# A change to a kernel

A Trainium2 kernel in raw Bass. Each change is traced through the code before it is run; then its result is given, and at the end why.

## The inputs

From the reference program:

~~~python
D_MODEL = 1024
BATCH = 1
SEQ = 256
DEPTH = 2
MLSTM_HEADS = 4
MLSTM_QK_DIM = 128
MLSTM_V_DIM = 256
MLSTM_CHUNK = 64
CONV_K = 4
SB_HEADS = 16
SB_HEAD_DIM = D_MODEL // SB_HEADS
Q_BLOCK = 128
N_EXPERTS = 64
TOP_K = 8
N_GROUPS = 8
TOPK_GROUPS = 4
EXPERT_FF = 128
SHARED_FF = 256
ROUTED_SCALE = 2.5
EPS = 1e-6
MLSTM_QK = MLSTM_HEADS * MLSTM_QK_DIM
MLSTM_V = MLSTM_HEADS * MLSTM_V_DIM
SB_WIDTH = SB_HEADS * SB_HEAD_DIM
IN_WIDTH = 2 * MLSTM_QK + 2 * MLSTM_V + 2 * MLSTM_HEADS + 3 * SB_WIDTH + 2 * D_MODEL
kernel_name = 'hybrid_mlstm_stickbreak_moe'
_drawn_inputs = setup_inputs
def setup_inputs(seed: int = 0) -> dict:
    key = jax.random.key(seed)
    ks = jax.random.split(key, 24)
    nrm = lambda k, shape, sc: jax.random.normal(k, shape, jnp.float32) * sc
    E, F, FS = N_EXPERTS, EXPERT_FF, SHARED_FF
    return {
        'x': nrm(ks[0], (BATCH, SEQ, D_MODEL), 1.0),
        'c': nrm(ks[1], (BATCH, D_MODEL), 1.0),
        'ada_w': nrm(ks[2], (DEPTH, D_MODEL, 6 * D_MODEL), 0.5 * D_MODEL ** -0.5),
        'ada_b': nrm(ks[3], (DEPTH, 6 * D_MODEL), 0.02),
        'norm1_w': 1.0 + nrm(ks[4], (DEPTH, D_MODEL), 0.05),
        'w_in': nrm(ks[5], (DEPTH, D_MODEL, IN_WIDTH), D_MODEL ** -0.5),
        'conv_w': nrm(ks[6], (DEPTH, CONV_K, 2 * MLSTM_QK), CONV_K ** -0.5),
        'conv_b': nrm(ks[7], (DEPTH, 2 * MLSTM_QK), 0.02),
        'm_igate_b': nrm(ks[8], (DEPTH, MLSTM_HEADS), 0.1),
        'm_fgate_b': 3.0 + nrm(ks[9], (DEPTH, MLSTM_HEADS), 0.5),
        'm_norm_w': 1.0 + nrm(ks[10], (DEPTH, MLSTM_V), 0.05),
        'w_proj_a': nrm(ks[11], (DEPTH, MLSTM_V, D_MODEL), MLSTM_V ** -0.5),
        'w_proj_b': nrm(ks[12], (DEPTH, SB_WIDTH, D_MODEL), SB_WIDTH ** -0.5),
        'w_out': nrm(ks[13], (DEPTH, D_MODEL, D_MODEL), D_MODEL ** -0.5),
        'norm2_w': 1.0 + nrm(ks[14], (DEPTH, D_MODEL), 0.05),
        'router_w': nrm(ks[15], (DEPTH, D_MODEL, E), D_MODEL ** -0.5),
        'router_b': nrm(ks[16], (DEPTH, E), 0.01),
        'w_gate': nrm(ks[17], (DEPTH, E, D_MODEL, F), D_MODEL ** -0.5),
        'w_up': nrm(ks[18], (DEPTH, E, D_MODEL, F), D_MODEL ** -0.5),
        'w_down': nrm(ks[19], (DEPTH, E, F, D_MODEL), F ** -0.5),
        'sh_gate': nrm(ks[20], (DEPTH, D_MODEL, FS), D_MODEL ** -0.5),
        'sh_up': nrm(ks[21], (DEPTH, D_MODEL, FS), D_MODEL ** -0.5),
        'sh_down': nrm(ks[22], (DEPTH, FS, D_MODEL), FS ** -0.5),
        'final_norm_w': 1.0 + nrm(ks[23], (D_MODEL,), 0.05),
    }
def setup_inputs(seed=0):
    import zlib
    import numpy as np
    out = dict(_drawn_inputs(seed))
    spreads = {}
    factors = {'conv_b': 4.56, 'm_igate_b': 64.0}
    for name, (base, spread) in spreads.items():
        noise = np.random.default_rng([zlib.crc32(name.encode()), seed]).standard_normal(out[name].shape)
        drawn = base * np.exp(spread * noise) if base else spread * noise
        out[name] = __import__('jax').numpy.asarray(drawn.astype(out[name].dtype))
    for name, factor in factors.items():
        out[name] = (out[name] * factor).astype(out[name].dtype)
    return out
~~~

## The kernel

This version passes the check below. Parts that the changes do not touch are left out, as marked.

~~~python
from contextlib import ExitStack
import concourse.bass as bass
from concourse import mybir
F32 = mybir.dt.float32
F32R = mybir.dt.float32r
ALU = mybir.AluOpType
ACT = mybir.ActivationFunctionType
AX = mybir.AxisListType
P = 128
EPS = 1e-6
ROUTED_SCALE = 2.5
TOP_K, TOPK_GROUPS, N_GROUPS = 8, 4, 8
RING = 4
AHEAD = RING - 1
MASKED = -1e30
# ... lines 16 to 23 stand in the diff
def hold(eng, sem):
    eng.sem_inc(sem, 1)
class Steps:
    def __init__(self, eng, sem, per_layer):
        self.eng, self.sem, self.per_layer = eng, sem, per_layer
        self.base, self.k = 0, 0
    def at(self, base):
        self.base, self.k = base, 0
    def count(self, ins):
        self.k += 1
        ins.then_inc(self.sem, 1)
    def wait_for(self, k):
        self.eng.wait_ge(self.sem, self.base + k)
    def link(self, ins):
        self.count(ins)
        self.wait_for(self.k)
def trunk(nc, x, c, ada_w, ada_b, norm1_w, w_in, conv_w, conv_b, m_igate_b, m_fgate_b, m_norm_w,
          w_proj_a, w_proj_b, w_out, norm2_w, router_w, router_b, w_gate, w_up, w_down,
          sh_gate, sh_up, sh_down, final_norm_w, gates_dram, out):
    _, T, D = x.shape
    L = ada_w.shape[0]
    TB, KB = T // P, D // P
    E, FF = w_gate.shape[1], w_gate.shape[3]
    H = m_igate_b.shape[1]
    QK = conv_w.shape[2] // (2 * H)
    V = w_proj_a.shape[1] // H
# ... lines 50 to 57 left out
    PAIRS_IT, SB_U = 4, 16
# ... lines 59 to 61 left out
    EXP_IT = 4
# ... lines 63 to 70 left out
    with ExitStack() as ctx:
        def sb(name, shape, dt=F32):
            return ctx.enter_context(nc.sbuf_tensor(name, shape, dt))
        def sem(name):
            return ctx.enter_context(nc.semaphore(name))
        PS = ctx.enter_context(nc.psum_tensor("PS", [P, 8, 512], F32))
# ... lines 77 to 80 left out
        ada_acc = sb("ada_acc", [P, 2 * D])
        x_sb = sb("x_sb", [P, TB, D])
        h_hi = sb("h_hi", [P, KB, T], F32R)
        h_lo = sb("h_lo", [P, KB, T], F32R)
        hm_hi = sb("hm_hi", [P, KB, T], F32R)
        hm_lo = sb("hm_lo", [P, KB, T], F32R)
        hs_hi = sb("hs_hi", [P, KB, T], F32R)
# ... lines 88 to 98 stand in the diff
        sp_hi = sb("sp_hi", [P, 2, CAUSAL], F32R)
        sp_lo = sb("sp_lo", [P, 2, CAUSAL], F32R)
# ... lines 101 to 114 left out
        sig = sb("sig", [P, 2, T])
# ... lines 116 to 118 left out
        gate_b = M_sb
        ident = sb("ident", [P, P])
# ... lines 121 to 125 left out
        zeros_r = sb("zeros_r", [P, P], F32R)
        head_sel = sb("head_sel", [H, H, P])
        cond = sb("cond", [P, KB])
        c_sb = sb("c_sb", [P, 2, KB])
# ... lines 130 to 134 left out
        ab = sb("ab", [P, 2, 2, KB])
# ... lines 136 to 138 left out
        st = sb("st", [P, 8, 2])
# ... lines 140 to 142 left out
        rep = sb("rep", [P, TB, E])
        gts = sb("gts", [P, TB, E])
        m8 = sb("m8", [P, TB, N_GROUPS, 8])
        gp = sb("gp", [P, TB, 16])
        gr = sb("gr", [P, TB, 16])
# ... lines 148 to 154 stand in the diff
        r_i, r_f, r_b, r_m, r_t, r_e = rows
        w_s0, w_s1 = M_sb, att[:].rearrange("p a b -> p (a b)")[:, 0:H * P].rearrange("p (h t) -> p h t", h=H)
        S_f, S_hi, S_lo = sp[:, 0, :], sp_hi[:, 0, :], sp_lo[:, 0, :]
        hmn = zt[:, :, 0:V]
# ... lines 159 to 165 left out
        c_loaded = sem("c_loaded")
# ... lines 167 to 170 left out
        ada_zero = sem("ada_zero")
        ada0_loaded = [sem(f"ada0_loaded{i}") for i in range(3)]
        ada0_used = sem("ada0_used")
        adan_loaded = sem("adan_loaded")
        adan_used = sem("adan_used")
# ... lines 176 to 184 stand in the diff
        par_ready = sem("par_ready")
        acc_ready = sem("acc_ready")
        ada_red = sem("ada_red")
        ab_ready = sem("ab_ready")
        row_a = sem("row_a")
        row_v = sem("row_v")
# ... lines 191 to 235 left out
        bank_done = sem("bank_done")
        mix_added = sem("mix_added")
        rt_ready = sem("rt_ready")
        sc_turned = sem("sc_turned")
# ... lines 240 to 245 stand in the diff
        hid_full = sem("hid_full")
        hidhi_ready = sem("hidhi_ready")
        hid_ready = sem("hid_ready")
        out_ready = sem("out_ready")
        stored = sem("stored")
        dve_step = sem("dve_step")
        pool_held, pe_held, dve_held = sem("pool_held"), sem("pe_held"), sem("dve_held")
        EV = E + 2
        ND = STEPS
# ... lines 255 to 264 stand in the diff
                sp_e.dma_start(raw[:, i % RING, 0:width].rearrange("p (k n) -> p k n", n=src.shape[-1]),
                               src).then_inc(raw_loaded[i % RING], 16)
            def cols(w, l, col, n=P, k0=0, nk=KB):
                v = w[ds(l), :, ds(col, n)].rearrange("o (p k) n -> (o p) k n", k=KB)
# ... lines 269 to 272 left out
            for k in range(KB):
                if k >= 3:
                    sp_e.wait_ge(ada0_used, k - 2)
                sp_e.dma_start(ada0_raw[k % 3], ada_w[0:1, :, 0:2 * D].rearrange("o (p k) n -> (o p) k n", k=KB)[:, k, :]
                               ).then_inc(ada0_loaded[k % 3], 16)
            with sp_e.Fori(0, L) as l:
                g = l * GL
                load(cols(w_in, l, MI, 2 * H), g, 0, 2 * H * KB)
                with sp_e.Fori(0, NPAIR // PAIRS_IT) as it:
                    gi = g + g_sb + it * (SB_U // RING)
                    col = it * (PAIRS_IT * P)
# ... lines 284 to 321 left out
                with sp_e.Fori(0, E // EXP_IT - 1) as it:
                    for n in range(EXP_IT):
                        expert_units(it * EXP_IT + (n + 1), g + g_moe + it * 3, 3 * (n + 1),
                                     expert_out(l, it * EXP_IT + n))
                for n in range(EXP_IT - 1):
                    e = E - EXP_IT + 1 + n
                    expert_units(e, g + g_moe + (E // EXP_IT - 1) * 3, 3 * (n + 1), expert_out(l, e - 1))
                load(cols(sh_gate, l, P), g + g_post, 0)
# ... lines 330 to 342 stand in the diff
                ins.then_inc(consts, 1)
                pool.wait_ge(consts, ks[0])
            step(nc.gpsimd.memset(ones[:], 1.0))
            step(nc.gpsimd.memset(ident[:], 0.0))
            step(nc.gpsimd.affine_select(out=ident[:], in_=ident[:], compare_op=ALU.not_equal, fill=1.0,
                                         base=0, pattern=[[-1, P]], channel_multiplier=1))
# ... lines 349 to 352 left out
            step(nc.gpsimd.affine_select(out=f, in_=f, compare_op=ALU.is_gt, fill=MASKED,
                                         base=0, pattern=[[1, P]], channel_multiplier=-1))
# ... lines 355 to 357 left out
            step(nc.gpsimd.affine_select(out=f, in_=f, compare_op=ALU.is_ge, fill=0.0,
                                         base=0, pattern=[[-1, P]], channel_multiplier=1))
            step(nc.gpsimd.tensor_copy(negtri[:], f))
            step(nc.gpsimd.memset(head_sel[:], 0.0))
            step(nc.gpsimd.affine_select(out=head_sel[:], in_=head_sel[:], compare_op=ALU.not_equal, fill=1.0,
                                         base=0, pattern=[[-1, H], [0, P]], channel_multiplier=1))
# ... lines 364 to 366 left out
            def conditioning(l, part):
                pool.wait_ge(ada_red, l * 3 + part)
                hold(pool, pool_held)
                nc.gpsimd.memset(ada_acc[:], 0.0).then_inc(ada_zero, 1)
                pool.wait_ge(ada_zero, l * 3 + part)
                hold(pool, pool_held)
                with pool.Fori(0, KB // 2) as it:
# ... lines 374 to 386 left out
                    for j in range(2):
                        pool.wait_ge(ada_scaled, l * 16 + n * 2 + (j + 1))
                        pool.wait_ge(ada_summed, n * 2 + (j + 2))
                        hold(pool, pool_held)
                        nc.gpsimd.tensor_tensor(ada_acc[:], ada_acc[:], ada_raw[:, j, :], ALU.add).then_inc(ada_summed, 1)
                pool.wait_ge(ada_summed, l * 16 + (8 * part + 2))
# ... lines 393 to 400 stand in the diff
                load_small(par_rows[0:NT * KB, :], conv_w[ds(l)].rearrange("o t (b p) -> (o t b) p", p=P))
                load_small(par_rows[NT * KB:NT * KB + KB, :], conv_b[ds(l), :].rearrange("o (b p) -> (o b) p", p=P))
# ... lines 403 to 409 left out
                load_small(gbias[:, 1:2], m_fgate_b[ds(l), :].rearrange("o h -> h o"))
# ... lines 411 to 416 stand in the diff
                    nc.gpsimd.memset(w.bitcast(F32), 0.0).then_inc(q_zeroed, 1)
                pool.dma_start(g2_sb[:], ada_b[ds(l), 5 * D:6 * D].to_broadcast([P, D])).then_inc(g2_loaded, 16)
                conditioning(l, 1)
                pool.wait_ge(w_ready, l * (2 * H) + 2 * H)
                hold(pool, pool_held)
                for w in (w_s0[:, :, 0:P], w_s1):
# ... lines 423 to 446 stand in the diff
                        nl = nc.s_assert_within(l + 1, 0, L - 1,
                                                skip_runtime_bounds_check_because="l < L - 1 in this branch")
                        pool.dma_start(ada_raw[:, 0, 0:D],
                                       ada_w[ds(nl), :, ds(half * D, D)].rearrange(
                                           "o (p k) n -> (o p) k n", k=KB)[:, ds(k), :]).then_inc(adan_loaded, 16)
                        pool.wait_ge(adan_loaded, (l * 16 + it + 1) * 16)
                        hold(pool, pool_held)
                        nc.gpsimd.tensor_tensor(ada_raw[:, 0, 0:D], ada_raw[:, 0, 0:D],
                                                cond[:, ds(k)].to_broadcast([P, D]), ALU.mult).then_inc(ada_scaled, 1)
                        pool.wait_ge(ada_scaled, l * 32 + it + 17)
# ... lines 457 to 462 stand in the diff
        @block.scalar
        def _(act):
            act.wait_ge(c_loaded, 16)
            nc.scalar.activation(c_sb[:, 1, :], c_sb[:, 0, :], ACT.Sigmoid).then_inc(sig_ready, 1)
            def split(g, i, width=1024):
                act.wait_ge(unit_used, g * RING + i + 1)
                act.wait_ge(raw_loaded[i % RING], (g + i // RING + 1) * 16)
                nc.scalar.activation(w_hi[:, i % RING, 0:width], raw[:, i % RING, 0:width], ACT.Copy
                                     ).then_inc(hi_ready, 1)
            def used(g, i):
                act.wait_ge(unit_used, g * RING + (i + 1 + RING))
            def norm_in(order, whole):
# ... lines 475 to 494 stand in the diff
                nc.scalar.activation(r_t, r_t, ACT.Exp, scale=-1.0).then_inc(row_a, 1)
                act.wait_ge(row_a, l * 3 + 1)
                nc.scalar.activation(r_t, r_t, ACT.Ln, bias=1.0).then_inc(row_a, 1)
                act.wait_ge(row_v, l * 3 + 4)
                nc.scalar.activation(r_e, r_e, ACT.Exp, scale=-1.0).then_inc(row_a, 1)
                with act.Fori(0, NPAIR // PAIRS_IT) as it:
                    gi = g + g_sb + it * (SB_U // RING)
                    pr = l * NPAIR + it * PAIRS_IT
                    def att_part(n):
# ... lines 504 to 506 left out
                        nc.scalar.activation(att_hi[:], att[:], ACT.Copy).then_inc(atthi_ready, 1)
                    def av_part(n, jj):
                        act.wait_ge(av_done, n + 1)
                        for a in range(2):
                            q = slice(a * DH, (a + 1) * DH)
                            nc.scalar.activation(hs_hi[q, ds(jj), :],
                                                 PS[q, 3:4, a * T:(a + 1) * T], ACT.Copy).then_inc(hshi_ready, 1)
                    def ga_part(i, jj, bank=2):
                        split(gi, i + AHEAD)
                        used(gi, i)
                        nc.scalar.activation(ga_sb[:, ds(jj), :], PS[:, bank:bank + 1, 0:T], ACT.Copy).then_inc(g_evac, 1)
# ... lines 518 to 554 left out
                for h in range(H):
                    nc.scalar.activation(w_s1[:, h, :], M_sb[:, h, P:T], ACT.Exp, bias=ucol[:, 1, h:h + 1],
                                         scale=-1.0).then_inc(w_ready, 1)
                act.wait_ge(w_ready, l * (2 * H) + H)
                for h in range(H):
                    nc.scalar.activation(w_s0[:, h, :], M_sb[:, h, :], ACT.Exp, bias=ucol[:, 0, h:h + 1],
                                         scale=-1.0).then_inc(w_ready, 1)
                with act.Fori(0, H) as it:
# ... lines 563 to 587 left out
                    for t in range(TB):
                        nc.scalar.activation(hmn[:, t, :], PS[:, 4 + t, 0:V], ACT.Square, scale=st[:, 2, t:t + 1],
                                             accum_out=st[:, 3, t:t + 1]).then_inc(sq_ready, 1)
                    split(gi, 8 + AHEAD)
                    used(gi, 8)
                    nc.scalar.activation(gb_sb[:, ds(it * 2, 2), :], PS[:, 7, :].rearrange("p (a t) -> p a t", t=T),
                                         ACT.Copy).then_inc(g_evac, 1)
                    act.wait_ge(hmf_ready, n + 1)
                    nc.scalar.activation(hm_hi[:, ds(it * 2, 2), :], conv[:], ACT.Copy).then_inc(hmhi_ready, 1)
                with act.Fori(0, KB // 2) as it:
                    gi = g + g_pj + it * (PJ_U // RING)
                    for b in range(2):
# ... lines 600 to 608 left out
                        nc.scalar.activation(h_hi[:, ds(it * 2 + b), :], y1.rearrange("p (a t) -> p a t", a=1),
                                             ACT.Copy).then_inc(yhi_ready, 1)
                for i in range(8):
# ... lines 612 to 618 stand in the diff
                split(g + g_out, 10 + AHEAD)
                def hidden(n, par, gi, i):
                    used(gi, i)
                    nc.scalar.activation(sig[:, par, :], PS[:, 6 + par, 0:T], ACT.Silu).then_inc(silu_ready, 1)
                    act.wait_ge(hid_full, n + 4)
# ... lines 624 to 629 stand in the diff
                        split(gi, 3 * e + AHEAD)
                        split(gi, 3 * e + 1 + AHEAD)
                        hidden(l * EV + it * EXP_IT + (e + 1), e % 2, gi, 3 * e + 1)
# ... lines 633 to 637 left out
        def _(dve):
            steps = Steps(dve, dve_step, ND)
            link = steps.link
            v = nc.vector
            dve.sem_inc(lo_ready, RING)
            dve.sem_inc(s_ready, 1)
            dve.sem_inc(yf_ready, 2)
# ... lines 645 to 657 stand in the diff
                v.scalar_tensor_tensor(ada_acc[:], ada0_raw[k % 3], cond[:, k:k + 1], ada_acc[:], ALU.mult, ALU.add
                                       ).then_inc(ada0_used, 1)
                dve.wait_ge(ada0_used, k + 1)
            dve.sem_inc(adan_used, 1)
            def split(g, i, width=1024):
                dve.wait_ge(hi_ready, g * RING + i + 1)
                s = i % RING
                v.tensor_tensor(w_lo[:, s, 0:width], raw[:, s, 0:width], w_hi[:, s, 0:width].bitcast(F32),
# ... lines 666 to 699 stand in the diff
                                    h_hi[:, 2 * b:2 * b + 2, :].bitcast(F32), ALU.subtract).then_inc(h_ready, 1)
                full(0)
                for b in range(1, 4):
                    full(b)
                    low(b - 1)
                low(3)
            def factor(which, cols):
# ... lines 707 to 725 stand in the diff
                link(v.tensor_scalar(r_f, PS[0:H, 4, T:2 * T], gbias[:, 1:2], None, ALU.add))
                link(v.tensor_scalar(r_b, r_f, -1.0, None, ALU.mult))
                v.tensor_tensor(r_t, r_f, r_b, ALU.max).then_inc(row_v, 1)
# ... lines 729 to 734 left out
                v.tensor_tensor(r_e, r_b, r_f, ALU.add).then_inc(row_v, 1)
# ... lines 736 to 738 left out
                ins.then_inc(row_v, 1)
                n_head = steps.k
                with dve.Fori(0, NPAIR // PAIRS_IT) as it:
                    gi = g + g_sb + it * (SB_U // RING)
                    pr = l * NPAIR + it * PAIRS_IT
                    def att_part(n):
                        dve.wait_ge(atthi_ready, n + 1)
                        v.tensor_tensor(att_lo[:], att[:], att_hi[:].bitcast(F32), ALU.subtract).then_inc(attlo_ready, 1)
# ... lines 747 to 798 left out
                with dve.Fori(0, H) as it:
# ... lines 800 to 809 left out
                    for j in range(NT):
                        for a in range(2):
# ... lines 812 to 814 left out
                            else:
                                steps.wait_for(base_conv + 2 * j - 1 + a)
# ... lines 817 to 826 left out
                    v.tensor_tensor(conv[:, 1, :], conv[:, 1, :], sig[:, 1, :], ALU.mult).then_inc(qkf_ready, 1)
                    dve.wait_ge(qkhi_ready, l * (NPAIR + H) + it + (NPAIR + 1))
                    v.tensor_tensor(qk_lo[:], conv[:], qk_hi[:].bitcast(F32), ALU.subtract).then_inc(qk_ready, 1)
                    dve.wait_ge(vhi_ready, l * NVAL + it + (NPAIR // 2 + 1))
# ... lines 831 to 837 stand in the diff
                                    ALU.mult)
                    v.tensor_tensor(S_f[:, T:CAUSAL], PS[:, 3, T:CAUSAL],
# ... lines 840 to 847 stand in the diff
                    link(v.tensor_scalar(st[:, 4, :], den, -1.0, None, ALU.mult))
# ... lines 849 to 858 stand in the diff
                    split(gi, 8 + AHEAD)
# ... lines 860 to 867 left out
                    v.tensor_tensor(hm_lo[:, ds(it * 2, 2), :], conv[:], hm_hi[:, ds(it * 2, 2), :].bitcast(F32),
                                    ALU.subtract).then_inc(hm_ready, 1)
# ... lines 870 to 872 left out
                dve.wait_ge(ada_red, l * 3 + 3)
# ... lines 874 to 961 left out
                def hidden(n, par, gate):
# ... lines 963 to 967 left out
                    ins.then_inc(hid_full, 1)
                    dve.wait_ge(hidhi_ready, n + 1)
                    v.tensor_tensor(hid_lo[:, par, :], conv[:, par, :], hid_hi[:, par, :].bitcast(F32),
                                    ALU.subtract).then_inc(hid_ready, 1)
                hidden(l * EV, 1, None)
                dve.wait_ge(gt_done, l * 1 + 1)
                v.tensor_copy(gT, PS[0:E, 4, 0:T]).then_inc(gT_ready, 1)
                n_moe = n_pj + steps.k
                with dve.Fori(0, E // EXP_IT) as it:
                    gi = g + g_moe + it * 3
                    steps.at(l * ND + n_moe + it * EXP_IT)
                    for e in range(EXP_IT):
# ... lines 980 to 1013 stand in the diff
            pe.sem_inc(unit_used, RING)
            pe.wait_ge(consts, N_CONST)
            def three(out, a, b, start, stop, check=False):
# ... lines 1017 to 1024 stand in the diff
                pe.wait_ge(lo_ready, g * RING + (i + 1 + RING))
# ... lines 1026 to 1033 left out
            def token_major(g, i, q):
                w = unit(g, i, V, 4)
                for t in range(TB):
                    for k in range(4):
                        kk = 4 * q + k
                        ins = three(PS[:, 1, t * V:(t + 1) * V],
                                    (h_hi[:, kk, t * P:(t + 1) * P], h_lo[:, kk, t * P:(t + 1) * P]),
                                    (w[0][:, k, :], w[1][:, k, :]), kk == 0 and t == 0, kk == KB - 1)
# ... lines 1042 to 1052 stand in the diff
                for k in range(KB):
                    ins = mm(PS[:, bank, out_col + k:out_col + k + 1], ada_acc[:, off + k:off + D:KB], ones[:, 0:1],
                             start=True, stop=True, skip_group_check=True)
# ... lines 1056 to 1061 left out
            with pe.Fori(0, L) as l:
# ... lines 1063 to 1066 left out
                nc.tensor.transpose(PS[:, 6, 0:NROW], par_rows[:], ident[0:NROW, 0:NROW]).then_inc(par_t, 1)
                pe.wait_ge(acc_ready, l * 3 + 1)
                ones_cols(0, 0, 7)
                ones_cols(D, KB, 7).then_inc(ada_red, 1)
# ... lines 1071 to 1079 left out
                with pe.Fori(0, NPAIR // PAIRS_IT) as it:
# ... lines 1081 to 1092 left out
                    def sums(n, j):
                        pe.wait_ge(splo_ready, n + 1)
                        o0, o1 = PS[:, 4 + 2 * (j % 2), :], PS[:, 5 + 2 * (j % 2), :]
                        for w in (spf_hi, spf_lo):
# ... lines 1097 to 1099 left out
                            ins = mm(o1[:, 0:T], negtri[:], w[:, 2 * T:2 * CAUSAL], start=False, stop=w is spf_lo,
                                     skip_group_check=True)
# ... lines 1102 to 1140 left out
                with pe.Fori(0, H) as it:
# ... lines 1142 to 1159 left out
                    for t in range(TB):
                        for s in range(t + 1):
                            col = t * P if s == 0 else T
# ... lines 1163 to 1185 left out
                for i in range(8):
# ... lines 1187 to 1189 left out
                    for t in range(TB):
                        bank = (6 if i < 4 else 0) + t
                        for k in range(2):
                            kk = 2 * q + k
# ... lines 1194 to 1209 left out
                def down(g, i, n, par, stop=False):
                    w = unit(g, i, 512, 2)
                    pe.wait_ge(hid_ready, n + 1)
                    for t in range(TB):
                        for h in range(2):
# ... lines 1215 to 1217 left out
                            if stop and 2 * t + h < 3:
                                ins.then_inc(bank_done, 1)
# ... lines 1220 to 1223 left out
                hold(pe, pe_held)
                for t in range(TB):
                    ins = nc.tensor.transpose(PS[:, 5, t * E:(t + 1) * E], scT[:, t * P:(t + 1) * P], ident[0:E, 0:E])
# ... lines 1227 to 1240 stand in the diff
                        down(gi, 3 * e + 2, l * EV + it * EXP_IT + e, 1 - e % 2)
                        hidden(gi, 3 * e + 3, 1 - e % 2)
                down(g + g_post, 2, l * EV + E, 1)
                down(g + g_post, 3, l * EV + (E + 1), 0, True)
# ... lines 1245 to 1259 left out
    gates = nc.dram_tensor("gates_dram", (experts, tokens), _mybir.dt.float32, kind="Internal").ap()
# ... lines 1261 to 1264 left out
~~~

## The check

Each version is built for the chip and then run in the instruction-level simulator with its race detector on. The run must end, and the outputs must be finite and agree with the reference within bounds. A version can fail by a data race, a semaphore race, a deadlock, NaN or inf, wrong values, a read of memory that it has not written, or a refusal by the build. The simulator fills memory that was never written with NaN and refuses most reads of bytes that still belong to an earlier tile. The race detector takes semaphore waits and drains, with what follows from them, as order. Queue order serves between TensorE's matmuls and transposes, except in the row-tile case below; on another engine it does not order a compute instruction's write after an earlier compute instruction's read, whatever the distance. It also counts as data races, when nothing orders them, two engines on one PSUM bank and 32-partition quadrant, reads included; two matmuls from different row tiles of one tiling mode into one bank and quadrant; and two Pool instructions in which different Q7 cores both read or both write the same 16 partitions, the cores being counted from each operand's start partition. A wait on an engine's compute instruction covers its earlier compute instructions. Most reads of SBUF or PSUM bytes last written under another tensor's name are refused, padding included.

## Change 1, to the kernel above

~~~diff
--- before.py
+++ after.py
@@ -16,8 +16,8 @@
 FAR = 3e38
 N_SMALL = 11
 N_CONST = 17
-N_HEAD = 22
-STEPS = 230
+N_HEAD = 25
+STEPS = 248
 LEXP = "natural_log_exp_and_others"
 def ds(i, n=1):
     return bass.ds(i, n)
@@ -88,11 +88,12 @@
         hs_lo = sb("hs_lo", [P, KB, T], F32R)
         ga_sb = sb("ga_sb", [P, KB, T])
         gb_sb = sb("gb_sb", [P, KB, T])
-        squares = ga_sb[:].rearrange("p a b -> p (a b)").rearrange("p (t d) -> p t d", t=TB)
+        xn = ga_sb[:].rearrange("p a b -> p (a b)").rearrange("p (t d) -> p t d", t=TB)
         g1_sb = sb("g1_sb", [P, D])
         g2_sb = sb("g2_sb", [P, D])
         ada0_raw = [ada_raw[:, 0, :], ada_raw[:, 1, :], gb_sb[:].rearrange("p a b -> p (a b)")]
         h_full = gb_sb[:, 0:4, :].rearrange("p (a b) t -> p a (b t)", a=2)
+        h_part = gb_sb[:].rearrange("p (a b) t -> p a (b t)", b=2)
         qz_hi, qz_lo = hm_hi[:, 0:2, :], hm_lo[:, 0:2, :]
         zt = sb("zt", [P, 2, CAUSAL])
         sp = sb("sp", [P, 2, CAUSAL])
@@ -148,7 +149,6 @@
         t8 = sb("t8", [P, TB, 8])
         gm = sb("gm", [P, 2, TB, N_GROUPS])
         gT, scT = mo_sb[0:E, 0, :], mo_sb[0:E, 1, :]
-        diag = sig[:, :, 0:P]
         row_keep = [conv[0:H, 0, :], conv[0:H, 1, :], mo_sb[0:H, 1, :]]
         rows = [sp[0:H, 0, 0:T], att[0:H, 0, 0:T], sp[0:H, 1, 0:T], att[0:H, 1, 0:T],
                 zt[0:H, 0, 0:T], zt[0:H, 1, 0:T]]
@@ -176,9 +176,10 @@
         g2_loaded = sem("g2_loaded")
         consts = sem("consts")
         ss_done = sem("ss_done")
-        diag_ready = sem("diag_ready")
+        xn_ready = sem("xn_ready")
         tr_done = sem("tr_done")
         hf_ready = sem("hf_ready")
+        hfa_ready = sem("hfa_ready")
         hhi_ready = sem("hhi_ready")
         h_ready = sem("h_ready")
         par_t = sem("par_t")
@@ -240,6 +241,7 @@
         gts_ready = sem("gts_ready")
         gt_done = sem("gt_done")
         gT_ready = sem("gT_ready")
+        gb_done = sem("gb_done")
         gT_stored = sem("gT_stored")
         gate_loaded = [sem("gate_loaded0"), sem("gate_loaded1")]
         silu_ready = sem("silu_ready")
@@ -255,10 +257,13 @@
         block = ctx.enter_context(nc.Block())
         BY_ROWS = [(0, 0), (0, 1), (1, 0), (1, 1)]
         BY_HALVES = [(0, 0), (1, 0), (0, 1), (1, 1)]
+        def two(w):
+            return w.rearrange("p (a t) -> p a t", a=2)
         def scores_bank(par):
             return PS[:, 4 + 2 * par:6 + 2 * par, :].rearrange("p a b -> p (a b)")[:, 0:2 * CAUSAL]
         @block.sync
         def _(sp_e):
+            sp_e.dma_start(c_sb[:, 0, :], c.rearrange("o (p k) -> (o p) k", k=KB)).then_inc(c_loaded, 16)
             sp_e.dma_start(x_sb[:], x.rearrange("o (t p) d -> p (o t) d", p=P)).then_inc(x_loaded, 16)
             def load(src, g, i, width=1024):
                 sp_e.wait_ge(lo_ready, g * RING + i + 1)
@@ -330,13 +335,13 @@
                 load(cols(sh_up, l, P), g + g_post, 1)
                 load(expert_out(l, E - 1), g + g_post, 2)
                 load(shared_out(l, 1), g + g_post, 3)
-            sp_e.wait_ge(out_ready, 1)
-            sp_e.dma_start(out.rearrange("o (t p) d -> p (o t) d", p=P), x_sb[:]).then_inc(stored, 16)
-            sp_e.wait_ge(stored, 16)
+            for t in range(TB):
+                sp_e.wait_ge(out_ready, t + 1)
+                sp_e.dma_start(out[0, t * P:(t + 1) * P, :], x_sb[:, t, :]).then_inc(stored, 16)
+            sp_e.wait_ge(stored, TB * 16)
         @block.gpsimd
         def _(pool):
             pool.sem_inc(ada_summed, 2)
-            pool.dma_start(c_sb[:, 0, :], c.rearrange("o (p k) -> (o p) k", k=KB)).then_inc(c_loaded, 16)
             ks = [0]
             def step(ins):
                 ks[0] += 1
@@ -393,8 +398,6 @@
                 pool.sem_inc(acc_ready, 1)
             assert ks[0] == N_CONST, ks[0]
             with pool.Fori(0, L) as l:
-                pool.wait_ge(adan_used, l * 16 + 1)
-                pool.sem_inc(acc_ready, 1)
                 small = []
                 def load_small(dst, src):
                     small.append(pool.dma_start(dst, src).then_inc(par_loaded, 16))
@@ -411,6 +414,8 @@
                 load_small(g1_sb[:], ada_b[ds(l), 2 * D:3 * D].to_broadcast([P, D]))
                 load_small(rb[:], router_b[ds(l), :].to_broadcast([P, E]))
                 assert len(small) == N_SMALL
+                pool.wait_ge(adan_used, l * 16 + 1)
+                pool.sem_inc(acc_ready, 1)
                 pool.wait_ge(mix_added, l * 8 + 4)
                 hold(pool, pool_held)
                 for w in (qz_hi, qz_lo):
@@ -423,24 +428,20 @@
                     nc.gpsimd.affine_select(out=w, in_=w, compare_op=ALU.is_ge, fill=0.0, base=0,
                                             pattern=[[0, H], [1, P]], channel_multiplier=-1).then_inc(w_masked, 1)
                 conditioning(l, 2)
+                pool.wait_ge(ada_red, l * 3 + 3)
+                hold(pool, pool_held)
+                nc.gpsimd.memset(ada_acc[:], 0.0).then_inc(ada_zero, 1)
+                pool.wait_ge(ada_zero, l * 3 + 3)
+                hold(pool, pool_held)
                 pool.wait_ge(gT_ready, l * 1 + 1)
                 hold(pool, pool_held)
                 pool.dma_start(gates_dram, gT).then_inc(gT_stored, 16)
                 pool.wait_ge(gT_stored, l * 16 + 16)
                 hold(pool, pool_held)
-                pool.wait_ge(ada_red, l * 3 + 3)
-                hold(pool, pool_held)
-                nc.gpsimd.memset(ada_acc[:], 0.0).then_inc(ada_zero, 1)
-                pool.wait_ge(ada_zero, l * 3 + 3)
-                hold(pool, pool_held)
+                for e in (2, 3):
+                    pool.dma_start(gate_b[:, e, :], gates_dram[e:e + 1, :].to_broadcast([P, T])).then_inc(gate_loaded[1], 16)
                 with pool.Fori(0, 2) as half, pool.Fori(0, KB) as k:
                     it = half * KB + k
-                    for s in range(2):
-                        pool.wait_ge(hid_full, l * EV + it * EXP_IT + (2 * s + 2))
-                        hold(pool, pool_held)
-                        src = gates_dram[ds(it * EXP_IT + 2 * s, 2), :].rearrange("(o e) t -> o (e t)", o=1).to_broadcast([P, 2 * T])
-                        pool.dma_start(gate_b[:, 2 * s:2 * s + 2, :].rearrange("p e t -> p (e t)"), src
-                                       ).then_inc(gate_loaded[s], 16)
                     with pool.If_lt(pool.to_reg(l), L - 1):
                         pool.wait_ge(adan_used, l * 16 + it + 1)
                         hold(pool, pool_held)
@@ -457,6 +458,14 @@
                         hold(pool, pool_held)
                         nc.gpsimd.tensor_tensor(ada_acc[:, ds(half * D, D)], ada_acc[:, ds(half * D, D)],
                                                 ada_raw[:, 0, 0:D], ALU.add).then_inc(adan_used, 1)
+                    with pool.If_lt(pool.to_reg(it), E // EXP_IT - 1):
+                        nx = nc.s_assert_within(it + 1, 0, E // EXP_IT - 1,
+                                                skip_runtime_bounds_check_because="it is below the last in this branch")
+                        for e in range(EXP_IT):
+                            pool.wait_ge(hid_full, l * EV + it * EXP_IT + (e + 5))
+                            hold(pool, pool_held)
+                            pool.dma_start(gate_b[:, e, :], gates_dram[ds(nx * EXP_IT + e), :].to_broadcast([P, T])
+                                           ).then_inc(gate_loaded[e // 2], 16)
             pool.wait_ge(mix_added, L * 8 + 4)
             pool.dma_start(g1_sb[:], final_norm_w.rearrange("(o d) -> o d", o=1).to_broadcast([P, D])
                            ).then_inc(par_loaded, 16)
@@ -475,20 +484,30 @@
                 for t, h in order:
                     act.wait_ge(mix_added, whole)
                     whole = whole + 1
-                    nc.scalar.activation(squares[:, t, h * 512:(h + 1) * 512], x_sb[:, t, h * 512:(h + 1) * 512],
+                    nc.scalar.activation(xn[:, t, h * 512:(h + 1) * 512], x_sb[:, t, h * 512:(h + 1) * 512],
                                          ACT.Square, accum_out=st[:, h, t:t + 1]).then_inc(ss_done, 1)
-            def norm_hi(n):
+            def norm_hi(n, first):
+                act.wait_ge(ab_ready, n + 1)
+                which = 0 if first else 1
                 for b in range(4):
+                    kk = 2 * b + 1
+                    if b >= 2:
+                        act.wait_ge(h_ready, n * 4 + (b - 1))
+                    act.wait_ge(tr_done, n * 4 + b + 1)
+                    nc.scalar.activation(h_full[:, b % 2, T:2 * T], PS[:, b, T:2 * T], ACT.Identity,
+                                         scale=ab[:, which, 0, kk:kk + 1], bias=ab[:, which, 1, kk:kk + 1]
+                                         ).then_inc(hfa_ready, 1)
+                    act.wait_ge(hfa_ready, n * 4 + (b + 1))
                     act.wait_ge(hf_ready, n * 4 + (b + 1))
                     nc.scalar.activation(h_hi[:, 2 * b:2 * b + 2, :], h_full[:, b % 2, :].rearrange(
                         "p (k t) -> p k t", t=T), ACT.Copy).then_inc(hhi_ready, 1)
             with act.Fori(0, L) as l:
                 g = l * GL
+                norm_in(BY_ROWS, l * 8 + 1)
                 split(g, 0, 2 * H * KB)
                 split(g, 1)
                 split(g, 2)
-                norm_in(BY_ROWS, l * 8 + 1)
-                norm_hi(l * 2)
+                norm_hi(l * 2, True)
                 split(g, 3)
                 nc.scalar.preload_act_table_set(LEXP)
                 act.wait_ge(row_v, l * 3 + 3)
@@ -612,7 +631,7 @@
                     split(g + g_out, i + 1 + AHEAD, E * KB if i + 1 + AHEAD == 9 else 1024)
                 norm_in(BY_HALVES, l * 8 + 5)
                 split(g + g_out, 9 + AHEAD)
-                norm_hi(l * 2 + 1)
+                norm_hi(l * 2 + 1, False)
                 used(g + g_out, 9)
                 nc.scalar.activation(scT, PS[0:E, 4, 0:T], ACT.Sigmoid
                                      ).then_inc(rt_ready, 1)
@@ -624,6 +643,8 @@
                     nc.scalar.activation(hid_hi[:, par, :], conv[:, par, :], ACT.Copy).then_inc(hidhi_ready, 1)
                 split(g + g_out, 11 + AHEAD)
                 hidden(l * EV, 1, g + g_out, 11)
+                act.wait_ge(gb_done, l * 1 + 1)
+                nc.scalar.activation(gate_b[:, 0:2, :], two(PS[:, 5, :]), ACT.Copy).then_inc(gate_loaded[0], 32)
                 with act.Fori(0, E // EXP_IT) as it:
                     gi = g + g_moe + it * 3
                     for e in range(EXP_IT):
@@ -645,13 +666,11 @@
             dve.sem_inc(hm_ready, 1)
             dve.sem_inc(y_ready, 1)
             dve.sem_inc(hid_full, 3)
-            dve.wait_ge(consts, N_CONST)
+            v.memset(ada_acc[:], 0.0).then_inc(row_v, 1)
             dve.wait_ge(x_loaded, 16)
             dve.sem_inc(mix_added, 4)
             dve.wait_ge(sig_ready, 1)
             v.tensor_tensor(cond[:], c_sb[:, 0, :], c_sb[:, 1, :], ALU.mult).then_inc(row_v, 1)
-            dve.wait_ge(row_v, 1)
-            v.memset(ada_acc[:], 0.0).then_inc(row_v, 1)
             dve.wait_ge(row_v, 2)
             for k in range(KB):
                 dve.wait_ge(ada0_loaded[k % 3], (k // 3 + 1) * 16)
@@ -666,34 +685,37 @@
                                 ALU.subtract).then_inc(lo_ready, 1)
             def used(g, i):
                 dve.wait_ge(unit_used, g * RING + (i + 1 + RING))
-            def rsqrt(a, y, t):
-                link(v.tensor_scalar(y.bitcast(mybir.dt.int32), a.bitcast(mybir.dt.int32), -0.5, 1597463007.0,
-                                     ALU.mult, ALU.add))
+            def rsqrt(b, y, t):
+                link(v.tensor_scalar(y.bitcast(mybir.dt.int32), b.bitcast(mybir.dt.int32), -0.5,
+                                     1597463007.0 - 2.0 ** 22 - 2.0 ** 31, ALU.mult, ALU.add))
+                col = [slice(0, 1), slice(1, 2)]
                 for i in range(3):
-                    link(v.scalar_tensor_tensor(t, y, -0.5, y, ALU.mult, ALU.mult))
-                    link(v.tensor_tensor(t, t, a, ALU.mult))
-                    link(v.scalar_tensor_tensor(a if i == 2 else y, t, 1.5, y, ALU.add, ALU.mult))
+                    for c in col:
+                        if i:
+                            steps.wait_for(steps.k - 1)
+                        steps.count(v.scalar_tensor_tensor(t[:, c], y[:, c], b[:, c], y[:, c], ALU.mult, ALU.mult))
+                    for c in col:
+                        steps.wait_for(steps.k - 1)
+                        steps.count(v.scalar_tensor_tensor(y[:, c], t[:, c], 1.5, y[:, c], ALU.subtract, ALU.mult))
+                steps.wait_for(steps.k)
             def rstd(n):
                 dve.wait_ge(ss_done, n * 4 + 4)
                 link(v.tensor_tensor(st[:, 1, :], st[:, 0, :], st[:, 1, :], ALU.add))
-                link(v.tensor_scalar(st[:, 1, :], st[:, 1, :], 1.0 / D, EPS, ALU.mult, ALU.add))
+                link(v.tensor_scalar(st[:, 1, :], st[:, 1, :], 0.5 / D, 0.5 * EPS, ALU.mult, ALU.add))
                 rsqrt(st[:, 1, :], st[:, 7, :], st[:, 6, :])
             def norm(n):
                 rstd(n)
                 for t in range(TB):
-                    v.tensor_scalar(diag[:, t, :], ident[:], st[:, 1, t:t + 1], None, ALU.mult
-                                    ).then_inc(diag_ready, 1)
+                    v.tensor_scalar(xn[:, t, :], x_sb[:, t, :], st[:, 7, t:t + 1], None, ALU.mult
+                                    ).then_inc(xn_ready, 1)
             def modulated(n, which):
                 def full(b):
                     if b >= 2:
                         dve.wait_ge(h_ready, n * 4 + (b - 1))
                     dve.wait_ge(tr_done, n * 4 + b + 1)
-                    for k in range(2):
-                        kk = 2 * b + k
-                        ins = v.tensor_scalar(h_full[:, b % 2, k * T:(k + 1) * T], PS[:, b, k * T:(k + 1) * T],
-                                              ab[:, which, 0, kk:kk + 1], ab[:, which, 1, kk:kk + 1],
-                                              ALU.mult, ALU.add)
-                    ins.then_inc(hf_ready, 1)
+                    kk = 2 * b
+                    v.tensor_scalar(h_full[:, b % 2, 0:T], PS[:, b, 0:T], ab[:, which, 0, kk:kk + 1],
+                                    ab[:, which, 1, kk:kk + 1], ALU.mult, ALU.add).then_inc(hf_ready, 1)
                 def low(b):
                     dve.wait_ge(hhi_ready, n * 4 + b + 1)
                     v.tensor_tensor(h_lo[:, 2 * b:2 * b + 2, :], h_full[:, b % 2, :].rearrange("p (k t) -> p k t", t=T),
@@ -707,19 +729,20 @@
                 link(v.tensor_tensor(ab[:, which, 0, :], cols, bcol[:, 2 * which + 1, :], ALU.add))
                 link(v.scalar_tensor_tensor(ab[:, which, 0, :], ab[:, which, 0, :], 1.0, nw[:, which, :],
                                             ALU.add, ALU.mult))
+                dve.sem_inc(ab_ready, 1)
             with dve.Fori(0, L) as l:
                 g = l * GL
                 steps.at(l * ND)
+                norm(l * 2)
                 split(g, 0, 2 * H * KB)
                 split(g, 1)
-                split(g, 2)
-                norm(l * 2)
                 dve.wait_ge(par_t, l * 1 + 1)
                 link(v.tensor_copy(par[:], PS[:, 6, 0:NROW]))
                 dve.wait_ge(ada_red, l * 3 + 1)
                 link(v.tensor_tensor(ab[:, 0, 1, :], PS[:, 7, 0:KB], bcol[:, 0, :], ALU.add))
                 factor(0, PS[:, 7, KB:2 * KB])
                 modulated(l * 2, 0)
+                split(g, 2)
                 split(g, 3)
                 used(g, 0)
                 link(v.tensor_scalar(r_i, PS[0:H, 4, 0:T], gbias[:, 0:1], None, ALU.add))
@@ -831,7 +854,6 @@
                     v.tensor_tensor(v_lo[:, :, 0:V], PS[:, 1, :].rearrange("p (a v) -> p a v", v=V),
                                     v_hi[:, :, 0:V].bitcast(F32), ALU.subtract).then_inc(v_ready, 1)
                     split(gi, 4 + AHEAD)
-                    split(gi, 5 + AHEAD)
                     dve.wait_ge(s_done, n + 1)
                     dve.wait_ge(w_masked, l * 2 + 2)
                     v.tensor_tensor(S_f[:, 0:T], PS[:, 3, 0:T], w_s0[:, ds(it), :].rearrange("p a t -> p (a t)"),
@@ -840,8 +862,8 @@
                                     w_s1[:, ds(it), :].rearrange("p a t -> p (a t)"), ALU.mult).then_inc(sf_ready, 1)
                     dve.wait_ge(shi_ready, n + 1)
                     v.tensor_tensor(S_lo, S_f, S_hi.bitcast(F32), ALU.subtract).then_inc(s_ready, 1)
+                    split(gi, 5 + AHEAD)
                     split(gi, 6 + AHEAD)
-                    split(gi, 7 + AHEAD)
                     dve.wait_ge(num_done, n + 1)
                     den = PS[:, 4:6, V:V + 1].rearrange("p a b -> p (a b)")
                     em = emcol[:, :, ds(it)].rearrange("p a b -> p (a b)")
@@ -849,10 +871,11 @@
                     link(v.tensor_tensor(st[:, 4, :], st[:, 4, :], den, ALU.max))
                     link(v.tensor_tensor(st[:, 4, :], st[:, 4, :], em, ALU.max))
                     v.reciprocal(st[:, 2, :], st[:, 4, :]).then_inc(r_ready, 1)
+                    split(gi, 7 + AHEAD)
                     dve.wait_ge(sq_ready, n * 2 + 2)
-                    link(v.tensor_scalar(st[:, 5, :], st[:, 3, :], 1.0 / V, EPS, ALU.mult, ALU.add))
+                    link(v.tensor_scalar(st[:, 5, :], st[:, 3, :], 0.5 / V, 0.5 * EPS, ALU.mult, ALU.add))
                     rsqrt(st[:, 5, :], st[:, 7, :], st[:, 6, :])
-                    link(v.tensor_tensor(st[:, 6, :], st[:, 5, :], st[:, 2, :], ALU.mult))
+                    link(v.tensor_tensor(st[:, 6, :], st[:, 7, :], st[:, 2, :], ALU.mult))
                     for t in range(TB):
                         v.tensor_scalar(hmn[:, t, :], PS[:, 4 + t, 0:V], st[:, 6, t:t + 1], None, ALU.mult
                                         ).then_inc(hmn_ready, 1)
@@ -980,34 +1003,36 @@
                         split(gi, 3 * e + AHEAD)
                         split(gi, 3 * e + 1 + AHEAD)
                         if e % 2 == 0:
-                            dve.wait_ge(gate_loaded[e // 2], (l * (E // EXP_IT) + it + 1) * 16)
+                            dve.wait_ge(gate_loaded[e // 2], (l * (E // EXP_IT) + it + 1) * 32)
                         hidden(l * EV + it * EXP_IT + (e + 1), e % 2, e)
                         split(gi, 3 * e + 2 + AHEAD)
                 n_post = n_moe + E
                 steps.at(l * ND + n_post)
                 split(g + g_post, AHEAD)
                 hidden(l * EV + (E + 1), 0, None)
-                for t in range(TB):
-                    for h in range(2):
-                        if 2 * t + h < 3:
-                            dve.wait_ge(bank_done, l * 5 + (2 * t + h + 3))
+                base = steps.k
+                for i in range(5):
+                    if i < 4:
+                        if i < 3:
+                            dve.wait_ge(bank_done, l * 5 + (i + 3))
                         else:
                             used(g + g_post, 3)
-                        link(v.tensor_tensor(h_full[:, h, :], PS[:, 2 * t + h, :], g2_sb[:, h * 512:(h + 1) * 512],
-                                             ALU.mult))
-                        ins = v.tensor_tensor(x_sb[:, t, h * 512:(h + 1) * 512], x_sb[:, t, h * 512:(h + 1) * 512],
-                                              h_full[:, h, :], ALU.add)
-                        ins.then_inc(mix_added, 1)
-                        dve.wait_ge(mix_added, l * 8 + (9 + 2 * t + h))
+                        steps.count(v.tensor_tensor(h_part[:, i, :], PS[:, i, :], g2_sb[:, i % 2 * 512:(i % 2 + 1) * 512],
+                                                    ALU.mult))
+                    if i:
+                        steps.wait_for(base + i)
+                        t, h = (i - 1) // 2, (i - 1) % 2
+                        v.tensor_tensor(x_sb[:, t, h * 512:(h + 1) * 512], x_sb[:, t, h * 512:(h + 1) * 512],
+                                        h_part[:, i - 1, :], ALU.add).then_inc(mix_added, 1)
+                dve.wait_ge(mix_added, l * 8 + 12)
                 total = n_post + steps.k
                 assert total == ND, total
             steps.at(L * ND)
             rstd(L * 2)
             dve.wait_ge(par_loaded, (L * N_SMALL + 1) * 16)
             for t in range(TB):
-                ins = v.scalar_tensor_tensor(x_sb[:, t, :], x_sb[:, t, :], st[:, 1, t:t + 1], g1_sb[:],
-                                             ALU.mult, ALU.mult)
-            ins.then_inc(out_ready, 1)
+                v.scalar_tensor_tensor(x_sb[:, t, :], x_sb[:, t, :], st[:, 7, t:t + 1], g1_sb[:],
+                                       ALU.mult, ALU.mult).then_inc(out_ready, 1)
         @block.tensor
         def _(pe):
             mm = nc.tensor.matmul
@@ -1017,8 +1042,6 @@
                 mm(out, a[0], b[0], start=start, stop=False, skip_group_check=True)
                 mm(out, a[0], b[1], start=False, stop=False, skip_group_check=True)
                 return mm(out, a[1], b[0], start=False, stop=stop, skip_group_check=True)
-            def two(w):
-                return w.rearrange("p (a t) -> p a t", a=2)
             def twice(w):
                 return w.to_broadcast([w.shape[0], 2, w.shape[2]])
             def unit(g, i, n, nk=KB):
@@ -1042,11 +1065,10 @@
                 ins.then_inc(unit_used, 1)
             def turn(n):
                 for t in range(TB):
-                    pe.wait_ge(diag_ready, n * 2 + (t + 1))
+                    pe.wait_ge(xn_ready, n * 2 + (t + 1))
                     for k in range(KB):
                         col = (k % 2) * T + t * P
-                        ins = mm(PS[:, k // 2, col:col + P], x_sb[:, t, k:D:KB], diag[:, t, :], start=True, stop=True,
-                                 skip_group_check=True)
+                        ins = nc.tensor.transpose(PS[:, k // 2, col:col + P], xn[:, t, k:D:KB], ident[:])
                         if t == 1 and k % 2:
                             ins.then_inc(tr_done, 1)
             def ones_cols(off, out_col, bank):
@@ -1227,14 +1249,19 @@
                 ins.then_inc(sc_turned, 1)
                 feat_major(g + g_out, 11, PS[:, 7, T:2 * T])
                 hidden(g + g_moe, 0, 0)
-                for b in range(4):
-                    mm(PS[:, b, :], zeros_r[:], h_hi[:, 0:2, :].rearrange("p a b -> p (a b)"), start=True, stop=False,
-                       skip_group_check=True)
                 pe.wait_ge(gts_ready, l * 1 + 1)
                 hold(pe, pe_held)
                 for t in range(TB):
                     ins = nc.tensor.transpose(PS[0:E, 4, t * P:(t + 1) * P], gts[:, t, :], ident[:])
                 ins.then_inc(gt_done, 1)
+                for b in range(4):
+                    mm(PS[:, b, :], zeros_r[:], h_hi[:, 0:2, :].rearrange("p a b -> p (a b)"), start=True, stop=False,
+                       skip_group_check=True)
+                pe.wait_ge(gT_ready, l * 1 + 1)
+                for e in range(2):
+                    ins = mm(PS[:, 5, e * T:(e + 1) * T], head_sel[:, e, :], gT[0:H, :], start=True, stop=True,
+                             skip_group_check=True)
+                ins.then_inc(gb_done, 1)
                 with pe.Fori(0, E // EXP_IT) as it:
                     gi = g + g_moe + it * 3
                     for e in range(EXP_IT):
~~~

### Trace

1. Hunks in order.
 - `N_HEAD` 22 to 25, `STEPS` 230 to 248.
 - `squares` becomes `xn` (view of `ga_sb`); `h_part` is a new view of `gb_sb`; `diag` goes.
 - Semaphores: `diag_ready` becomes `xn_ready`; `hfa_ready` and `gb_done` are new; `ab_ready` gains an increment in `factor` and a wait in `norm_hi`.
 - `two` moves out to the block level.
 - Sync: the `c_sb` load moves here from Pool; the output goes out in TB = 2 stores.
 - Pool: the `adan_used` wait and `acc_ready` increment move below the small loads; the `ada_acc` zeroing moves above the gate store; gate loads become one per expert, prefetched, with `gate_loaded` now counted by 32.
 - ACT: `norm_in` moves ahead of the splits; `norm_hi` now evacuates half of each bank 0 to 3; ACT copies bank 5 into `gate_b[:, 0:2]`.
 - DVE: the `consts` wait goes; the `ada_acc` memset moves first; `rsqrt` is rewritten; `norm` writes `xn`; `full` handles one half-bank; splits are reordered; the tail is pipelined through `h_part`; output is signalled per t.
 - PE: `turn` transposes `xn`; the bank-zeroing matmuls move after the `gts` transpose; two matmuls into bank 5 signal `gb_done`.

2. Step counts. The old `rsqrt` made 1 + 9 = 10 counts; the new one makes 1 + 3·4 = 13, which is +3. A layer calls it in the two norms and in the H = 4 head trips: 6·3 = 18, and 230 + 18 = 248. The head has one norm: 22 + 3 = 25. The tail makes 4 counts before and 4 after. The constants agree.

3. `rsqrt` values and waits. With b = half the mean square, b = 0.5 has bits 1056964608; -0.5 of that plus -554214945 (1597463007 - 4194304 - 2147483648) gives about -1082697249, the bits of a float near -0.97. The target is magnitude 1/sqrt(2b) = 1. Each `(t - 1.5) * y` flips the sign, so three trips end positive. For waits, let K be the count after the first link. The t writes are K+1 and K+2; the y of column 0 waits K+1 and becomes K+3; column 1 waits K+2 and becomes K+4; the next t of column 0 waits K+3. Each read follows its writer, and the last wait is for K+12. Values and order hold.

4. DVE start. `row_v` gets 1 from the memset and 1 from `cond`; `dve.wait_ge(row_v, 2)` needs both before the accumulation. The removed `consts` wait covered `ident` in the old `diag`, and that printed read is gone; PE still has `pe.wait_ge(consts, N_CONST)` for `ident`, `negtri` and `head_sel`. Left-out DVE lines might read other constants; that is not judged.

5. `norm` and `turn`. ACT writes squares into `xn`, DVE waits `ss_done` n*4 + 4, then overwrites `xn[:, t, :]` and increments `xn_ready`. PE waits n*2 + t + 1: for n = 0, values 1 and 2; for n = 3, 7 and 8. The transpose input is [128, 128] fp32 with `ident`, output to PSUM: legal. `tr_done` rises once per odd k at t = 1, so n*4 + b + 1 means both halves of bank b are complete.

6. Evacuation of banks 0 to 3. For n = 0, b = 0, DVE runs `dve.wait_ge(tr_done, n * 4 + b + 1)` = 1, then `v.tensor_scalar(h_full[:, b % 2, 0:T], PS[:, b, 0:T], ...)`. ACT runs `act.wait_ge(ab_ready, n + 1)` = 1 and `act.wait_ge(tr_done, n * 4 + b + 1)` = 1, then `nc.scalar.activation(h_full[:, b % 2, T:2 * T], PS[:, b, T:2 * T], ACT.Identity, ...)`. The SBUF outputs are disjoint. Are the PSUM reads in one bank? `PS` is [P, 8, 512] fp32, 2048 bytes per bank, and T = 256: columns 0:256 and 256:512 of bank 0, over all four quadrants.

7. Does anything order those two reads? `ab_ready` is raised in `factor`, before `modulated` begins, so it precedes DVE's read without covering it. `tr_done` is a common predecessor of both reads. `act.wait_ge(hf_ready, n * 4 + (b + 1))` stands after ACT's read, ahead of the Copy. DVE's first wait on an ACT result of this norm is `hhi_ready` in `low(b - 1)`, after `full(0)` and `full(1)`. For b = 0 no wait lies between the pair either way. For b = 2 both also wait `h_ready` n*4 + 1, a common predecessor again. For b = 3 it is n*4 + 2, equally common.

8. The Trainium skill's PSUM page states that a ScalarE read and a VectorE read of one bank and quadrant collide even at disjoint columns. The check counts reads too. Before the change `full` read both halves on DVE and ACT touched only SBUF there. This is therefore an unordered pair for every b, in both norms of both layers.

9. Could the `ab` and `h_full` sharing be a second fault? ACT's reads of `ab` finish before `hhi_ready`, which DVE waits on before later rewriting `ab`. `low(b)` reads ACT's half after `hhi_ready`. The reuse at b = 2 waits `h_ready` from `low(0)`. Those are ordered. Whether left-out lines also touch `ab_ready` cannot be told.

10. Is there a deadlock before it? ACT's `norm_in` needs `mix_added` 1 to 4, given by `dve.sem_inc(mix_added, 4)` after `x_loaded`. DVE's `norm` needs only `ss_done`; splits 0 and 1 then need `hi_ready`, which ACT gives before `norm_hi`. ACT waits `ab_ready`, which DVE raises once PE's `par_t` and `ada_red` arrive. No cycle shows in the printed lines, so the colliding pair is reached.

11. Gates. A trip's `hidden` for e is n = l·EV + 4·it + e + 1, so `hid_full` reaches n + 4 = l·EV + 4·it + e + 5, matching Pool's wait before it refills slot e. Each `gate_loaded` gains 32 per trip: ACT gives 32 or two DMAs give 16 each. At it = 15 the branch is skipped, after 15 refills plus the first fill: 16·32 matches DVE's last wait. The gate matmuls wait `gT_ready`; ACT reads bank 5 after `gb_done`.

12. Tail. i = 0 multiplies bank 0; i = 1 multiplies bank 1, waits base + 1 and adds part 0; i = 4 only adds part 3 after base + 4. Four slots of `h_part` are distinct, and `mix_added` ends at l*8 + 12. The per-t stores wait `out_ready` 1 and 2, and `stored` 32. All closed.

13. Forecast: on every schedule, the first `norm_hi` and `modulated` leave ACT's and DVE's reads of PSUM bank 0 unordered. The race detector should report that bank conflict; nothing certain is met earlier.

Verdict before the run: it fails with a data race (chance of passing: 4 in 100).

### Result

The version failed with a data race.

~~~text
PsumBankConflict: PSUM bank conflict (core 0): DVE READ(PS) and the earlier Activation READ(PS) both use PSUM bank 0, partitions 0-31, and nothing orders them: the earlier instruction is Activation instruction #9 and engine DVE is only synchronized with Activation instructions through #7.
Prior Instruction I-1172 : ACT Activation wait:S[tr_done]>=R[Activation_tmp_1169] out=[dt.float32@gb_sb_set+256:[[2048, 128], [1, 256]]] in=[dt.float32@PS_set+256:[[4096, 128], [1, 256]], dt.float32@ab_set+9:[[32, 128], [1, 1]], dt.float32@ab_set+1:[[32, 128], [1, 1]], 0] func=ActivationFunctionType.Identity  update:S[hfa_ready]++1
Current Instruction I-2140 : DVE TensorScalarPtr wait:S[tr_done]>=R[DVE_tmp_2137] out=[dt.float32@gb_sb_set:[[2048, 128], [1, 256]]] in=[dt.float32@PS_set:[[4096, 128], [1, 256]], dt.float32@ab_set:[[32, 128], [1, 1]], dt.float32@ab_set+8:[[32, 128], [1, 1]]] op0=AluOpType.mult reverse0=False op1=AluOpType.add reverse1=False apply_transpose=False is_tensor_scalar_addr=False is_scalar_tensor_tensor=False is_tensor_tensor_scan=False negate_second_output=False  update:S[hf_ready]++1
~~~

## Trying a fix

Steps 6 to 8 found this fault: ACT I-1172 reads `PS` columns 256:512 and DVE I-2140 columns 0:256 of bank 0, both behind a wait on `tr_done`. The `hf_ready` wait comes too late. ACT needs it before its read, keeping both engines' halves.

~~~diff
--- before.py
+++ after.py
@@ -495,9 +495,9 @@
                         act.wait_ge(h_ready, n * 4 + (b - 1))
                     act.wait_ge(tr_done, n * 4 + b + 1)
+                    act.wait_ge(hf_ready, n * 4 + (b + 1))
                     nc.scalar.activation(h_full[:, b % 2, T:2 * T], PS[:, b, T:2 * T], ACT.Identity,
                                          scale=ab[:, which, 0, kk:kk + 1], bias=ab[:, which, 1, kk:kk + 1]
                                          ).then_inc(hfa_ready, 1)
                     act.wait_ge(hfa_ready, n * 4 + (b + 1))
-                    act.wait_ge(hf_ready, n * 4 + (b + 1))
                     nc.scalar.activation(h_hi[:, 2 * b:2 * b + 2, :], h_full[:, b % 2, :].rearrange(
                         "p (k t) -> p k t", t=T), ACT.Copy).then_inc(hhi_ready, 1)
~~~

DVE reads bank b first, and its completed read raises `hf_ready` before ACT reads that bank. DVE can go on only to other banks. No cycle arises: `full(0)` and `full(1)` need nothing from this ACT loop, and `full(2)` needs `low(0)`, whose `hhi_ready` follows `hf_ready` for b = 0. No count or tile changes. The remaining risk is a later fault that the first one hid, perhaps in the gate prefetch or around left-out lines. Chance of passing: 80 in 100.

The patched version stopped with an error in the simulator.

~~~text
RuntimeError: Attempt to update semaphore #190 gate_loaded0 in software dma but it must start at 0 and instead its value is 32
~~~

### A second try, on top of the first

The bank conflict of the first try is gone; a fault that it hid now shows. The message says that a software DMA found `gate_loaded0` at 32, not 0. Change 1 made ACT copy bank 5 into `gate_b[:, 0:2, :]` with `.then_inc(gate_loaded[0], 32)`. In layer 0 Pool's first DMA on that semaphore waits `hid_full` 5, which follows DVE's wait for those 32, so the value is always 32. The Trainium skill's page "DMA: Bandwidth & Descriptors" asks for a dedicated semaphore, 0 at first DMA use. ACT's copy therefore needs its own semaphore. `gate_loaded[0]` then gains only 15 refills of 32 per layer, and DVE's count for e = 0 becomes (15·l + it)·32. `gate_loaded[1]` is raised by DMAs alone and keeps (16·l + it + 1)·32.

~~~diff
--- before.py
+++ after.py
@@ -243,4 +243,5 @@
         gT_ready = sem("gT_ready")
         gb_done = sem("gb_done")
+        gb_copied = sem("gb_copied")
         gT_stored = sem("gT_stored")
         gate_loaded = [sem("gate_loaded0"), sem("gate_loaded1")]
@@ -645,5 +646,5 @@
                 hidden(l * EV, 1, g + g_out, 11)
                 act.wait_ge(gb_done, l * 1 + 1)
-                nc.scalar.activation(gate_b[:, 0:2, :], two(PS[:, 5, :]), ACT.Copy).then_inc(gate_loaded[0], 32)
+                nc.scalar.activation(gate_b[:, 0:2, :], two(PS[:, 5, :]), ACT.Copy).then_inc(gb_copied, 1)
                 with act.Fori(0, E // EXP_IT) as it:
                     gi = g + g_moe + it * 3
@@ -996,4 +997,5 @@
                 dve.wait_ge(gt_done, l * 1 + 1)
                 v.tensor_copy(gT, PS[0:E, 4, 0:T]).then_inc(gT_ready, 1)
+                dve.wait_ge(gb_copied, l * 1 + 1)
                 n_moe = n_pj + steps.k
                 with dve.Fori(0, E // EXP_IT) as it:
@@ -1004,5 +1006,5 @@
                         split(gi, 3 * e + 1 + AHEAD)
                         if e % 2 == 0:
-                            dve.wait_ge(gate_loaded[e // 2], (l * (E // EXP_IT) + it + 1) * 32)
+                            dve.wait_ge(gate_loaded[e // 2], (l * (E // EXP_IT - 1 + e // 2) + it + e // 2) * 32)
                         hidden(l * EV + it * EXP_IT + (e + 1), e % 2, e)
                         split(gi, 3 * e + 2 + AHEAD)
~~~

ACT's fill is now counted in `gb_copied`, one per layer, so the DMA semaphore starts at 0. DVE waits for it after raising `gT_ready`, which lets PE finish bank 5 and ACT copy it, so no cycle shows. For e = 0 the waits run 0 to 480 in layer 0 and 480 to 960 in layer 1, matching 15 refills each. The risk is one more semaphore, a wait of 0, or a further hidden fault. Chance of passing: 83 in 100.

The patched version passed the check.

The run passes with both patches in place; nothing was run on a chip. The first orders the two PSUM reads, and the second gives ACT's fill its own count and leaves `gate_loaded[0]` to DMAs. Both faults are cured. Given up is the overlap of the two halves of one bank; the split of each bank and the gate prefetch stay.

## Why change 1 failed

The rule that decides the first fault is the check's, and the Trainium skill's PSUM page measures it on trn2: a ScalarE read beside a VectorE read in one bank and quadrant raises `PSUM_COLLISION`, even at disjoint columns, and mostly returns wrong data. A chip would be harmed whenever the two overlap (not run); the shared `tr_done` release makes that likely. Before the change only DVE read these banks here.

The rule of the second fault is that a semaphore raised by a software DMA must stand at 0 when its first DMA uses it. Before the change Pool's DMAs alone raised both `gate_loaded` semaphores.

The trace in hindsight. The forecast was right. Steps 6 to 8 decided it: one bank, two reading engines, no wait between them.

One phrase in step 7 is false: "DVE's first wait on an ACT result of this norm is `hhi_ready`". `rstd` has already waited for `ss_done` n*4 + 4, which ACT's squares raise. The true fact is that `hhi_ready` is the first wait able to cover ACT's bank reads, so the finding stands.

Step 11 counts correctly that "ACT gives 32 or two DMAs give 16 each", but it passes over what the mixture means for `gate_loaded[0]`: ACT raises it before its first DMA. The run of the first try stopped there.

The first result settles step 10's doubt for layer 0: both engines reached the pair, so no deadlock came before it. The patched version ran to its end with the tail of step 12 and the later norms unchanged but for the moved wait. Steps 4 and 9 set aside left-out lines openly. The other numbers recount correctly, including 230 + 18 = 248.

To carry over. When a change shares PSUM evacuation between ScalarE and VectorE, check that the two never read the same bank and 32-partition quadrant without a wait between them. Disjoint columns, or two reads released by the same semaphore value, are no protection. When a compute engine takes over a fill that a DMA made, check also who raises the semaphore: a sum that comes out right does not make it legal to raise a software DMA's semaphore before its first DMA.
